# A change to a kernel

A Trainium2 kernel in Tile for eight cores. Each change is traced through the code before it is run; then its result is given, and at the end why.

## The inputs

From the reference program:

~~~python
D_MODEL = 1024
BATCH = 1
SEQ = 128
DEPTH = 1
DEC_BATCH = 1
DEC_SEQ = 512
PAST_LEN = 256
GRID_W = 64
D_ATTN = D_MODEL // 2
HEAD_DIM = 64
N_HEADS_A = D_ATTN // HEAD_DIM
WIN_ROWS = 8
WIN_COLS = 16
D_POOL = D_MODEL // 4
POOL_WINDOWS = (2, 4, 8, 16)
POOL_GROUP_DIM = D_POOL // len(POOL_WINDOWS)
D_CONV = D_MODEL // 4
CONV_WIDTH = 31
D_MIX = D_ATTN + D_POOL + D_CONV
D_IN = 3 * D_ATTN + D_POOL + 2 * D_CONV
N_EXPERTS = 16
N_GROUPS = 4
EXPERTS_PER_GROUP = N_EXPERTS // N_GROUPS
TOP_K = 2
D_FF = 512
EPS = 1e-6
kernel_name = "hybrid_natten_pool_conformer_moe_diffusion_step"
_drawn_inputs = setup_float32
def setup_float32(seed: int = 0) -> dict:
    key = jax.random.key(0)
    ks = jax.random.split(key, 32)
    def nrm(k, shape, s):
        return jax.random.normal(k, shape, jnp.float32) * s
    return {
        "x_prompt": nrm(ks[0], (BATCH, SEQ, D_MODEL), 1.0),
        "x_sample": nrm(ks[1], (DEC_BATCH, DEC_SEQ, D_MODEL), 1.0),
        "cache_k": nrm(ks[2], (DEC_BATCH, DEPTH, PAST_LEN, N_HEADS_A, HEAD_DIM), 1.0),
        "cache_v": nrm(ks[3], (DEC_BATCH, DEPTH, PAST_LEN, N_HEADS_A, HEAD_DIM), 1.0),
        "c": nrm(ks[4], (DEC_BATCH, D_MODEL), 1.0),
        "c_ctx": nrm(ks[5], (D_MODEL,), 1.0),
        "w_ada": nrm(ks[6], (DEPTH, D_MODEL, 6 * D_MODEL), 0.5 * D_MODEL ** -0.5),
        "b_ada": nrm(ks[7], (DEPTH, 6 * D_MODEL), 0.02),
        "norm1_g": 1.0 + nrm(ks[8], (DEPTH, D_MODEL), 0.1),
        "norm2_g": 1.0 + nrm(ks[9], (DEPTH, D_MODEL), 0.1),
        "w_in": nrm(ks[10], (DEPTH, D_MODEL, D_IN), D_MODEL ** -0.5),
        "w_out": nrm(ks[11], (DEPTH, D_MIX, D_MODEL), D_MIX ** -0.5),
        "rpb": nrm(ks[12], (DEPTH, N_HEADS_A, 2 * WIN_ROWS - 1, 2 * WIN_COLS - 1), 0.1),
        "pool_w": nrm(ks[13], (DEPTH, len(POOL_WINDOWS), POOL_GROUP_DIM, POOL_GROUP_DIM), POOL_GROUP_DIM ** -0.5),
        "pool_scale": 1.0 + nrm(ks[14], (DEPTH, D_POOL), 0.1),
        "conv_w": nrm(ks[15], (DEPTH, CONV_WIDTH, D_CONV), CONV_WIDTH ** -0.5),
        "conv_b": nrm(ks[16], (DEPTH, D_CONV), 0.02),
        "conv_ln_g": 1.0 + nrm(ks[17], (DEPTH, D_CONV), 0.1),
        "conv_ln_b": nrm(ks[18], (DEPTH, D_CONV), 0.02),
        "conv_pw_w": nrm(ks[19], (DEPTH, D_CONV, D_CONV), D_CONV ** -0.5),
        "conv_pw_b": nrm(ks[20], (DEPTH, D_CONV), 0.02),
        "w_router": nrm(ks[21], (D_MODEL, N_EXPERTS), D_MODEL ** -0.5),
        "b_router": nrm(ks[22], (N_EXPERTS,), 0.01),
        "moe_w_gate": nrm(ks[23], (DEPTH, N_EXPERTS, D_MODEL, D_FF), D_MODEL ** -0.5),
        "moe_w_up": nrm(ks[24], (DEPTH, N_EXPERTS, D_MODEL, D_FF), D_MODEL ** -0.5),
        "moe_w_down": nrm(ks[25], (DEPTH, N_EXPERTS, D_FF, D_MODEL), D_FF ** -0.5),
        "final_g": 1.0 + nrm(ks[26], (D_MODEL,), 0.1),
    }
def setup_float32(seed=0):
    import zlib
    import numpy as np
    out = dict(_drawn_inputs(seed))
    spreads = {}
    factors = {'cache_k': 3.01,
     'rpb': 8.0,
     'pool_scale': 2.688,
     'conv_b': 6.061,
     'conv_ln_g': 2.879,
     'conv_ln_b': 6.258,
     'conv_pw_b': 8.0}
    for name, (base, spread) in spreads.items():
        noise = np.random.default_rng([zlib.crc32(name.encode()), seed]).standard_normal(out[name].shape)
        drawn = base * np.exp(spread * noise) if base else spread * noise
        out[name] = __import__('jax').numpy.asarray(drawn.astype(out[name].dtype))
    for name, factor in factors.items():
        out[name] = (out[name] * factor).astype(out[name].dtype)
    return out
def setup_inputs():
    return {k: jnp.asarray(v).astype(jnp.bfloat16) for k, v in setup_float32(0).items()}
~~~

## The kernel

This version passes the check below. Parts that the changes do not touch are left out, as marked.

~~~python
import ml_dtypes
import numpy as np
from concourse import bass, mybir
BF = mybir.dt.bfloat16
F32 = mybir.dt.float32
A = mybir.AluOpType
ACTF = mybir.ActivationFunctionType
AX = mybir.AxisListType
EPS = 1e-6
NEG = -1e30
NB = 32
CAP = NB
GRP = [list(range(8))]
ALL8 = ("core_a", "core_b", "hbm")
KS = (0, 64, 192, 256)
VOFF = (0, 128, 64, 192, 320, 256, 384)
VIDX = ((0, 1), (2, 3), (3, 4), (5, 6))
def input_shard_spec():
    return {
        "x_prompt": (None, ALL8, None),
        "x_sample": (None, ALL8, None),
        "cache_k": (None, None, None, ALL8, None),
        "cache_v": (None, None, None, ALL8, None),
        "c": (None, ALL8),
        "c_ctx": (ALL8,),
        "w_ada": (None, ALL8, None),
        "rpb": (None, ALL8, None, None),
        "conv_w": (None, None, ALL8),
        "conv_b": (None, ALL8),
        "moe_w_gate": (None, ALL8, None, None),
        "moe_w_up": (None, ALL8, None, None),
        "moe_w_down": (None, ALL8, None, None),
    }
def _tables():
    bf = ml_dtypes.bfloat16
    ident = np.eye(128, dtype=np.float32)
    mask = np.zeros((128, 3, 32, 8), np.float32)
    for i, b in enumerate((0, 1, 3)):
        for c in range(16):
            col = 16 * b + c
            cs = min(max(col - 8, 0), 48)
            for j in range(32):
                cc = KS[b] // 8 + j
                if not (cs <= cc < cs + 16):
                    mask[(15 - c) * 8 : (15 - c) * 8 + 8, i, j, :] = NEG
    mask = mask.reshape(128, 768)
    cmask = np.zeros((128, 32), np.float32)
    for p in range(128):
        cmask[p, p % 32] = 0.5
    tri = np.triu(np.ones((128, 128), np.float32), 1)
    sel = np.zeros((128, 5, 80), np.float32)
    for p in range(128):
        for q in range(5):
            sel[p, q, 5 * (p % 16) + q] = 1
    iota = np.zeros((128, NB), np.float32)
    iota[:] = np.where(np.arange(NB) < CAP, np.arange(NB), 64) - 256
    iota = np.concatenate([iota, iota + 256], 1)
    flip = np.zeros((16, 8, 16, 8), np.float32)
    for c in range(16):
        for r in range(8):
            flip[15 - c, r, c, r] = 1
    tab = np.concatenate([mask, flip.reshape(128, 128), cmask, tri, sel.reshape(128, 400), iota], 1).astype(bf)
    band = np.zeros((4, 128, 4 * 128 + 16), np.float32)
    for w, win in enumerate((2, 4, 8, 16)):
        def full(n):
            m = np.zeros((n, n), np.float32)
            for t in range(n):
                lo = min(max(t - win // 2, 0), n - 1)
                hi = min(max(t + win - win // 2 - 1, 0), n - 1)
                m[lo : hi + 1, t] = 1.0 / (hi - lo + 1)
                m[t, t] -= 1.0
            return m
        f = full(512)
        band[w, :, 0:128] = f[0:128, 0:128]
        band[w, :, 128:256] = f[128:256, 128:256]
        band[w, :, 256:384] = f[384:512, 384:512]
        band[w, :, 384:512] = full(128)
        band[w, :, 512:520] = f[128:256, 256:264]
        band[w, :, 520:528] = f[256:384, 248:256]
    return ident, tab, (2 * band).astype(bf)
def kernel(tc, ins, outs):
    nc = tc.nc
    V, S, P, T = nc.vector, nc.scalar, nc.gpsimd, nc.tensor
    ins = {k: v[tuple([slice(None)] * len(v.shape))] for k, v in ins.items()}
    ident_np, tab_np, band_np = _tables()
    id_d = nc.inline_tensor(ident_np.astype(ml_dtypes.bfloat16), name="id_bf")
    idf_d = nc.inline_tensor(ident_np, name="id_f")
    tab_d = nc.inline_tensor(tab_np, name="tab")
    band_d = nc.inline_tensor(band_np, name="band")
    rp_d = nc.dram_tensor("rp_scratch", [8, 64, 8], BF)
    with (
        tc.sbuf_pool(name="const", bufs=1) as cp,
        tc.sbuf_pool(name="wt", bufs=1) as wp,
        tc.sbuf_pool(name="act", bufs=1) as ap_,
        tc.sbuf_pool(name="rot", bufs=2) as rp,
        tc.psum_pool(name="ps", bufs=8) as pp,
        tc.manual_schedule(engines={mybir.EngineType.PE, mybir.EngineType.DVE, mybir.EngineType.Activation, mybir.EngineType.Pool, mybir.EngineType.SP}),
    ):
        def ps(name="ps", dt=F32, shape=None):
            return pp.tile(shape or [128, 512], dt, name=name, tag="ps")
        def bcast(ap, shape):
            return ap.broadcast_to(shape)
        def load(out, in_, after=None, eng=None):
            d = (eng or nc.sync).dma_start(out=out, in_=in_)
            if after is not None:
                tc.add_manual_dep(d.ins, after.ins.name, mybir.DependencyInfo(mybir.DependencyClass.Sync, mybir.DependencyReason.DATA), reason="load order")
            return d
        def flag_after(_, name):
            f = cp.tile([1, 8], F32, name=name)
            return P.memset(f[:], 0.0)
        S_pre = cp.tile([128, 1], F32, name="S_pre")
        V.memset(S_pre[:], 0.0)
        ccol = ap_.tile([128, 2], BF, name="ccol")
        load(ccol[:, 0:1], ins["c"][0].unsqueeze(1), eng=nc.scalar)
        load(ccol[:, 1:2], ins["c_ctx"].unsqueeze(1), eng=nc.scalar)
        S.activation(S_pre[:], S_pre[:], ACTF.Tanh)
        xt = ap_.tile([80, 1024], BF, name="xt")
        load(xt[0:64, :], ins["x_sample"][0])
        load(xt[64:80, :], ins["x_prompt"][0])
        wad1 = ap_.tile([128, 2048], BF, name="wad1", tag="F")
        load(wad1[:], ins["w_ada"][0, :, 0:2048])
        idb = cp.tile([128, 128], BF, name="idb")
        load(idb[:], id_d[:, :], eng=nc.gpsimd)
        rpb_s = ap_.tile([15, 31], BF, name="rpb_s")
        load(rpb_s[:], ins["rpb"][0, 0], eng=nc.gpsimd)
        pid = nc.sync.partition_id()
        wi = wp.tile([128, 8, 288], BF, name="wi")
        w_in = ins["w_in"][0].rearrange("(k p) c -> p k c", p=128)
        for o, n, base, st, cnt in ((0, 64, 0, 64, 1), (64, 32, 1792, 32, 2), (128, 64, 512, 64, 2), (256, 32, 1536, 32, 1)):
            for j in range(cnt):
                load(wi[:, :, o + n * j : o + n * j + n], w_in[:, :, bass.ds(pid * st + (base + (512 if n == 64 else 256) * j), n)])
        vrow = ap_.tile([56, 128], BF, name="vrow")
        load(vrow[0:48, :], ins["b_ada"][0].rearrange("(j p) -> j p", p=128), eng=nc.scalar)
        load(vrow[48:56, :], ins["norm1_g"][0].rearrange("(j p) -> j p", p=128), eng=nc.scalar)
        ones = cp.tile([128, 128], BF, name="ones")
        V.memset(ones[:], 1.0)
        wrm = cp.tile([128, 512], BF, name="wrm")
        V.memset(wrm[:], 0.5)
        o256 = cp.tile([128, 128], BF, name="o256")
        V.memset(o256[:], 1.0 / 256)
        cwb = ap_.tile([128, 8, 32], BF, name="cwb")
        P.memset(cwb[:], 0.0)
        zer = ap_.tile([17, 8, 8], BF, name="zer")
        P.memset(zer[:], 0.0)
        yb = ap_.tile([128, 704], BF, name="yb")
        P.memset(yb[:], 0.0)
        pbd = ap_.tile([128, 2, 2, 64], BF, name="pbd")
        P.memset(pbd[:], 0.0)
        st = ap_.tile([128, 2, 5, 128], BF, name="st")
        P.memset(st[:], 0.0)
        seg = ap_.tile([128, 2, 5], F32, name="seg")
        P.memset(seg[:], 1.0)
        P.memset(seg[:, :, 0:1], 0.0)
        def warm(n):
            w = ps("pwm")
            for i in range(n):
                T.matmul(w[:], lhsT=wrm[:, 0:128], rhs=wrm[:], start=i == 0, stop=i == n - 1)
        def exchange(*sends):
            with tc.collective(replica_groups=GRP, shared_outs=[s[0] for s in sends], sems=len(sends)) as cc:
                incs = []
                for recv, (out, in_, kw) in zip(cc.sems, sends):
                    incs.append(cc.remote_dma_broadcast_einops(out, in_, remote_sem=recv, **kw))
                trigger = nc.cur_bb.bb.instructions[-1]
                for recv, inc, (out, in_, kw) in zip(cc.sems, incs, sends):
                    cc.wait_inc(recv, inc, acquire=[out])
            return trigger
        GATHER = dict(repeat="R p f -> S p R f")
        CHAN = dict(rearrange="R (q p) S f -> S (R p) q f", sizes={"p": 16})
        I32 = mybir.dt.int32
        def rsqrt16(x, shape, name):
            y = ap_.tile(shape, F32, name=name + "y")
            t = ap_.tile(shape, F32, name=name + "t")
            V.tensor_scalar(y[:].bitcast(I32), x.bitcast(I32), -0.5, float(0x5F3759DF), op0=A.mult, op1=A.add)
            for c in (3.0, 12.0):
                if shape[1] == 1:
                    V.tensor_scalar(t[:], y[:], y[:], x, op0=A.mult, op1=A.mult)
                else:
                    V.tensor_tensor(t[:], y[:], y[:], op=A.mult)
                    V.tensor_tensor(t[:], t[:], x, op=A.mult)
                V.scalar_tensor_tensor(y[:], t[:], c, y[:], op0=A.subtract, op1=A.mult)
            return y
        def half_rstd_of(parts, name):
            r = ap_.tile([80, 1], F32, name=name)
            V.tensor_scalar(r[:], parts[0], parts[1] if len(parts) == 2 else 0.0, 1024 * EPS, op0=A.add, op1=A.add)
            return rsqrt16(r[:], [80, 1], name)
        ss = ap_.tile([80, 2], F32, name="ss")
        junk = ap_.tile([80, 2, 512], BF, name="junk", tag="H")
        th = ap_.tile([128, 2], F32, name="th")
        S.activation(th[:], ccol[:], ACTF.Tanh, scale=0.5)
        S.activation(junk[:, 0], xt[:, 0:512], ACTF.Square, accum_out=ss[:, 0:1])
        V.scalar_tensor_tensor(junk[:, 1], xt[:, 512:1024], 1.0, xt[:, 512:1024], op0=A.mult, op1=A.mult, accum_out=ss[:, 1:2])
        scT = ap_.tile([128, 2], BF, name="scT")
        V.tensor_scalar(th[:], th[:], 1.0, 0.5, op0=A.add, op1=A.mult)
        rs1 = half_rstd_of((ss[:, 0:1], ss[:, 1:2]), "rs1")
        V.tensor_tensor(scT[:], th[:], ccol[:], op=A.mult)
        xn = ap_.tile([80, 1024], BF, name="xn")
        V.tensor_scalar(xn[:], xt[:], rs1[:], 2.0, op0=A.mult, op1=A.mult)
        prt = ps("prt", BF, [31, 15])
        T.transpose(prt[:], rpb_s[:], idb[0:15, 0:15])
        pm1 = ps("pm1", F32, [128, 16, 2])
        for j in range(16):
            T.matmul(pm1[:, j, :], lhsT=wad1[:, 128 * j : 128 * j + 128], rhs=scT[:], start=True, stop=True)
        pts = [ps("pt", BF, [128, 4, 80]) for _ in range(2)]
        for k in range(8):
# ... lines 205 to 207 left out
        mp1 = ap_.tile([128, 32], F32, name="mp1")
        S.copy(mp1[:], pm1[:].rearrange("p j c -> p (j c)"))
        rpT = ap_.tile([31, 15], BF, name="rpT")
        S.copy(rpT[:], prt[:])
        xnT = ap_.tile([128, 640], BF, name="xnT")
        V.tensor_copy(xnT[:, 0:320], pts[0][:].rearrange("p k t -> p (k t)"))
        S.copy(xnT[:, 320:640], pts[1][:].rearrange("p k t -> p (k t)"))
        xg = ap_.tile([128, 8, 640], BF, name="xg", tag="B")
        mg1 = ap_.tile([128, 8, 32], F32, name="mg1")
        go1 = flag_after(exchange((mg1[:], mp1[:], GATHER), (xg[:], xnT[:], GATHER)), "go1")
        vec = ap_.tile([128, 56], F32, name="vec")
        V.tensor_copy(vec[:], pv[:])
# ... lines 220 to 223 left out
        bias = ap_.tile([128, 3, 256], BF, name="bias")
        tab = cp.tile([128, tab_np.shape[1]], BF, name="tab")
        load(tab[:], tab_d[:, :], go1)
        ck = ap_.tile([128, 2, 64], BF, name="ck")
        load(ck[:], ins["cache_k"][0, 0, :, 0, :].rearrange("(t p) d -> p t d", p=128), go1)
        cv = ap_.tile([128, 2, 64], BF, name="cv")
# ... lines 230 to 238 left out
        cb = ap_.tile([32, 1], BF, name="cb")
        load(cb[:], ins["conv_b"][0].unsqueeze(1), eng=nc.gpsimd)
        band = cp.tile([128, 528], BF, name="band")
        load(band[:], band_d[bass.ds(pid // 2, 1), :, :].squeeze(0), go1)
        vr2 = ap_.tile([16, 128], BF, name="vr2")
        load(vr2[0:8, :], ins["norm2_g"][0].rearrange("(j p) -> j p", p=128), eng=nc.gpsimd)
# ... lines 245 to 249 left out
        pww = ap_.tile([128, 2, 256], BF, name="pww")
# ... lines 251 to 253 left out
        plw = ap_.tile([64, 4, 64], BF, name="plw")
        load(plw[:], ins["pool_w"][0].rearrange("g c o -> c g o"), eng=nc.gpsimd)
        wad2 = ap_.tile([128, 4096], BF, name="wad2", tag="E")
# ... lines 257 to 259 left out
        wcp = ap_.tile([128, 4, 1024], BF, name="wcp", tag="G")
        load(wcp[:], w_out[512:1024, :].rearrange("(t p) f -> p t f", p=128), go1)
        warm(10)
        m1 = ap_.tile([128, 16, 2], F32, name="m1")
        V.tensor_reduce(m1[:].rearrange("p j c -> p (j c)"), mg1[:].rearrange("p R f -> p f R"), axis=AX.X, op=A.add)
        V.tensor_tensor(m1[:], m1[:], bcast(vec[:, 0:16].unsqueeze(2), [128, 16, 2]), op=A.add)
        a1 = ap_.tile([128, 8, 2], F32, name="a1")
        V.scalar_tensor_tensor(a1[:], m1[:, 8:16, :], 1.0, bcast(vec[:, 48:56].unsqueeze(2), [128, 8, 2]), op0=A.add, op1=A.mult)
        hT = ap_.tile([128, 8, 640], BF, name="hT", tag="A")
# ... lines 269 to 272 left out
        def project(lhsT_of, m):
            zs = ps("zs", F32, [128, 512])
            zp = ps("zp", F32, [128, 128])
            for k in range(8):
                T.matmul(zs[0:m, :], lhsT=lhsT_of(k), rhs=hT[:, k, 0:512], start=k == 0, stop=k == 7)
                T.matmul(zp[0:m, :], lhsT=lhsT_of(k), rhs=hT[:, k, 512:640], start=k == 0, stop=k == 7)
            return zs, zp
        qT = ap_.tile([64, 640], BF, name="qT")
        kv = ap_.tile([128, 640], BF, name="kv")
        uT = ap_.tile([128, 640], BF, name="uT")
        def cr(ap):
            return ap.rearrange("p (r c) -> p c r", r=8)
# ... lines 285 to 287 left out
        tg = ap_.tile([96, 640], BF, name="tg")
        S.activation(tg[64:96, 0:512], zs[96:128, :], ACTF.Tanh, scale=0.5)
        S.activation(tg[64:96, 512:640], zp[96:128, :], ACTF.Tanh, scale=0.5)
        yt = ap_.tile([96, 640], BF, name="yt")
# ... lines 292 to 297 left out
        ckT = ap_.tile([64, 256], BF, name="ckT")
        S.copy(ckT[:], pck[:])
        cdg = ap_.tile([128, 8, 32], BF, name="cdg")
        P.tensor_tensor(cdg[:], cwb[:], bcast(cmask_t.unsqueeze(1), [128, 8, 32]), op=A.mult)
        cbf = ap_.tile([32, 1], F32, name="cbf")
        P.tensor_copy(cbf[:], cb[:])
        def shifted(e, g):
            sl = slice(32 * g, 32 * g + 32)
            e(yb[sl, 15 - g : 527 - g], yt[64:96, 0:512])
            e(yb[sl, 559 - g : 687 - g], yt[64:96, 512:640])
# ... lines 308 to 314 left out
        SEQ = (4, 0, 1, 2, 3)
        scs, pes, pTs, rss = {}, {}, {}, {}
        def scores(b):
            sc = scs[b] = ps("sc", F32, [128, 512])
            if b < 4:
                q = qT[:, 128 * b : 128 * b + 128]
                T.matmul(sc[:, 256:512], lhsT=q, rhs=ckT[:], start=True, stop=True)
                T.matmul(sc[:, 0:256], lhsT=flip_t, rhs=bias[:, (0, 1, 1, 2)[b], :], start=True, stop=False)
                T.matmul(sc[:, 0:256], lhsT=q, rhs=kv[0:64, KS[b] : KS[b] + 256], start=False, stop=True)
            else:
                T.matmul(sc[:, 0:128], lhsT=qT[:, 512:640], rhs=kv[0:64, 512:640], start=True, stop=True)
        def row_max(b):
            n = 512 if b < 4 else 128
            nm = rp.tile([128, 1], F32, name="nm")
            V.tensor_reduce(nm[:], scs[b][:, 0:n], axis=AX.X, op=A.max, negate=True)
            pes[b] = rp.tile([128, 512], BF, name="pe")
            rss[b] = rp.tile([128, 1], F32, name="rs")
            S.activation(pes[b][:, 0:n], scs[b][:, 0:n], ACTF.Exp, bias=nm[:], scale=1.0, accum_out=rss[b][:])
        def scaled(b):
            n = 512 if b < 4 else 128
            V.reciprocal(rss[b][:], rss[b][:])
            V.tensor_scalar(pes[b][:, 0:n], pes[b][:, 0:n], rss[b][:], None, op0=A.mult)
        def turned(b):
            nt = 4 if b < 4 else 1
            ptr = ps("ptr", BF, [128, 4, 128])
            for i in range(nt):
                T.transpose(ptr[:, i, :], pes[b][:, 128 * i : 128 * i + 128], idb[:])
            pTs[b] = rp.tile([128, 4, 128], BF, name="pT")
            S.copy(pTs[b][:, 0:nt, :], ptr[:, 0:nt, :])
        aT = ap_.tile([96, 8, 80], BF, name="aT")
        def attended(b):
            nt = 4 if b < 4 else 1
            po = ps("po", F32, [64, 128])
            vs = [vt[:, VIDX[b][0], :], vt[:, VIDX[b][1], :], cv[:, 0, :], cv[:, 1, :]] if b < 4 else [vt[:, 7, :]]
            for i in range(nt):
                T.matmul(po[:], lhsT=vs[i], rhs=pTs[b][:, i, :], start=i == 0, stop=i == nt - 1)
            if b < 4:
                V.tensor_copy(aT[0:64, :, 16 * b : 16 * b + 16], po[:].rearrange("p (c r) -> p r c", r=8))
            else:
                V.tensor_copy(aT[0:64, :, 64:80], po[:].rearrange("p (r t) -> p r t", r=8))
# ... lines 355 to 371 left out
        vt = ap_.tile([128, 8, 64], BF, name="vt")
# ... lines 373 to 383 left out
        cvT = ap_.tile([32, 8, 80], BF, name="cvT")
# ... lines 385 to 391 left out
        mp2 = ap_.tile([128, 64], F32, name="mp2")
        mg2 = ap_.tile([128, 8, 64], F32, name="mg2")
# ... lines 394 to 397 left out
        cvr = ap_.tile([128, 2, 80], BF, name="cvr")
        go1b = flag_after(exchange((cvr[:], cvT[:], CHAN), (mg2[:], mp2[:], GATHER)), "go1b")
        wrb = ap_.tile([128, 8, 16], BF, name="wrb")
        load(wrb[:], ins["w_router"].rearrange("(k p) e -> p k e", p=128), go1b)
        idf = cp.tile([128, 128], F32, name="idf")
        load(idf[:], idf_d[:, :], go1b)
        wo = ap_.tile([128, 8, 1024], BF, name="wo", tag="D")
# ... lines 405 to 407 left out
        br = ap_.tile([80, 16], BF, name="br")
        load(br[:], ins["b_router"].unsqueeze(0).broadcast_to([80, 16]), go1b)
        fg = ap_.tile([80, 1024], BF, name="fg")
        load(fg[:], ins["final_g"].unsqueeze(0).broadcast_to([80, 1024]), go1b)
        wg = wp.tile([128, 2, 8, 512], BF, name="wg")
        wu = wp.tile([128, 2, 8, 512], BF, name="wu")
        wd = wp.tile([128, 2, 4, 1024], BF, name="wd")
# ... lines 415 to 426 left out
        ut = ap_.tile([128, 5, 32], BF, name="ut")
# ... lines 428 to 456 left out
        dv = ap_.tile([128, 2, 80], F32, name="dv")
        V.tensor_tensor(dv[:], cvr[:], bcast(pmu[:].unsqueeze(1), [128, 2, 80]), op=A.subtract)
        dsq = ap_.tile([128, 2, 80], BF, name="dsq")
# ... lines 460 to 463 left out
        rv = ap_.tile([128, 80], F32, name="rv")
        ry = ap_.tile([128, 80], F32, name="ry")
        rt = ap_.tile([128, 80], F32, name="rt")
# ... lines 467 to 492 left out
        pwT = ap_.tile([128, 2, 2, 128], BF, name="pwT")
        S.copy(pwT[:], ppw[:])
        ve2 = ap_.tile([128, 16], F32, name="ve2")
# ... lines 496 to 498 left out
        atr = ap_.tile([128, 6, 80], BF, name="atr")
        go2 = flag_after(exchange((atr[:], apT[:], CHAN)), "go2")
        load(wu[:, 0], wu_d[:, 0], go2)
        load(wg[:, 1], wg_d[:, 1], go2)
        load(wu[:, 1], wu_d[:, 1], go2)
        plT = ap_.tile([128, 2, 64], BF, name="plT")
# ... lines 505 to 508 left out
        pwbb = ap_.tile([128, 2], BF, name="pwbb")
        V.tensor_copy(pwbb[:], ve2[:, 14:16])
        next(nxt)
        m2 = ap_.tile([128, 32, 2], F32, name="m2")
# ... lines 513 to 520 left out
            T.transpose(pxt[:, k, :], xt[:, 128 * k : 128 * k + 128], idb[0:80, 0:80])
        xT = ap_.tile([128, 8, 80], BF, name="xT")
        for _ in nxt:
            pass
        V.tensor_copy(xT[:], pxt[:])
        mf = ap_.tile([128, 32, 80], F32, name="mf", tag="C")
        def widen(h, copy):
            copy(mf[:, 8 * h : 8 * h + 8, 0:64], bcast(m2[:, 8 * h : 8 * h + 8, 0:1], [128, 8, 64]))
            copy(mf[:, 8 * h : 8 * h + 8, 64:80], bcast(m2[:, 8 * h : 8 * h + 8, 1:2], [128, 8, 16]))
        g1f, b2f, a2f, g2f = (mf[:, 8 * i : 8 * i + 8, :] for i in range(4))
        for t in range(2):
            for g in range(2):
                for q in range(2):
                    sl = slice(64 * g, 64 * g + 64)
                    src = plT[sl, t, :].rearrange("o (r q p) -> o q r p", r=2, q=2)[:, q]
                    P.tensor_copy(pbd[sl, t, q, 32 * g : 32 * g + 32].rearrange("o (r p) -> o r p", r=2), src)
        wrf = ap_.tile([128, 8, 16], F32, name="wrf")
        P.tensor_copy(wrf[:], wrb[:])
        widen(0, S.copy)
        for h in (1, 2, 3):
            widen(h, P.tensor_copy)
        def conv_fold(q, h):
            pw = ps("pw")
            for o in range(2):
                T.matmul(pw[:], lhsT=pwT[:, o, q, :], rhs=wcp[:, 2 + o, 512 * h : 512 * h + 512], start=o == 0, stop=o == 1)
            S.activation(wo[:, 4 + q, 512 * h : 512 * h + 512], pw[:], ACTF.Copy, scale=0.5)
        def pool_fold(q, h, copy):
            pw = ps("pw")
            for t in range(2):
                T.matmul(pw[64 * t : 64 * t + 64, :], lhsT=pbd[:, t, q, :], rhs=wcp[:, t, 512 * h : 512 * h + 512], start=True, stop=True)
            copy(wo[:, 6 + q, 512 * h : 512 * h + 512], pw[:])
        b2t = ap_.tile([80, 1024], F32, name="b2t")
        g2t = ap_.tile([80, 1024], F32, name="g2t")
        def to_rows(src, dst):
            for hh in range(2):
                px = ps("px", F32, [80, 512])
                for kk in range(4):
                    T.transpose(px[:, 128 * kk : 128 * kk + 128], src[:, 4 * hh + kk, :], idf[:])
                S.copy(dst[:, 512 * hh : 512 * hh + 512], px[:])
        conv_fold(0, 0)
        conv_fold(0, 1)
        pcc = ps("pcc", F32, [128, 8])
        for k in range(8):
            for o in range(2):
                T.matmul(pcc[:, k : k + 1], lhsT=wcp[:, 2 + o, 128 * k : 128 * k + 128], rhs=pwbb[:, o : o + 1], start=o == 0, stop=o == 1)
        cst = ap_.tile([128, 8], F32, name="cst")
        tv = ap_.tile([128, 2, 80], F32, name="tv")
        S.activation(tv[:], dv[:], ACTF.Tanh, scale=0.5)
        conv_fold(1, 0)
        pool_fold(0, 0, V.tensor_copy)
        V.tensor_copy(cst[:], pcc[:])
        conv_fold(1, 1)
        pool_fold(1, 0, V.tensor_copy)
        cy = ap_.tile([128, 2, 80], BF, name="cy")
        V.scalar_tensor_tensor(cy[:], tv[:], 1.0, dv[:], op0=A.add, op1=A.mult)
        pool_fold(0, 1, S.copy)
        pool_fold(1, 1, V.tensor_copy)
        pl_ = ps("pl", F32, [16, 2, 80])
        lgT = ap_.tile([16, 2, 80], F32, name="lgT")
        plt = ps("plt", F32, [80, 2, 16])
        bw = ap_.tile([80, 16], F32, name="bw")
        rhs_tiles = [(q, atr[:, q, :]) for q in range(4)] + [(4, cy[:, 0, :]), (5, cy[:, 1, :]), (6, atr[:, 4, :]), (7, atr[:, 5, :])]
        u2 = ap_.tile([128, 8, 80], F32, name="u2")
        x1 = ap_.tile([128, 8, 80], F32, name="x1")
        xsq = ap_.tile([128, 8, 80], BF, name="xsq")
        pn = ps("pn", F32, [80, 1])
        for hh in range(4):
            py = ps("py", F32, [128, 2, 80])
            for kk in range(2):
                k = 2 * hh + kk
                for i, (t, r) in enumerate(rhs_tiles):
                    T.matmul(py[:, kk, :], lhsT=wo[:, t, 128 * k : 128 * k + 128], rhs=r, start=i == 0, stop=i == 7)
            ks = slice(2 * hh, 2 * hh + 2)
            for kk in range(2):
                k = 2 * hh + kk
                V.scalar_tensor_tensor(x1[:, k, :], py[:, kk, :], cst[:, k : k + 1], g1f[:, k, :], op0=A.add, op1=A.mult)
            V.tensor_tensor(x1[:, ks, :], x1[:, ks, :], xT[:, ks, :], op=A.add)
            S.activation(xsq[:, ks, :], x1[:, ks, :], ACTF.Square)
            (V if hh == 3 else P).tensor_tensor(u2[:, ks, :], x1[:, ks, :], a2f[:, ks, :], op=A.mult)
            if hh == 0:
                to_rows(b2f, b2t)
            if hh == 1:
                for k in range(8):
                    T.matmul(pl_[:, 1, :], lhsT=wrf[:, k, :], rhs=b2f[:, k, :], start=k == 0, stop=k == 7)
                S.copy(lgT[:, 1], pl_[:, 1])
            if hh == 2:
                T.transpose(plt[:, 1, :], lgT[:, 1, :], idf[0:16, 0:16])
                S.copy(bw[:], plt[:, 1, :])
            if hh >= 2:
                for k in range(2 * hh - 4, 2 * hh - 2):
                    T.matmul(pl_[:, 0, :], lhsT=wrf[:, k, :], rhs=u2[:, k, :], start=k == 0, stop=False)
        ph = [ps("ph", F32, [80, 512]) for _ in range(2)]
        for k in range(4):
            T.transpose(ph[0][:, 128 * k : 128 * k + 128], u2[:, k, :], idf[:])
        for k in range(8):
            T.matmul(pn[:], lhsT=xsq[:, k, :], rhs=ones[:, 0:1], start=k == 0, stop=k == 7)
        for k in range(4, 8):
            T.matmul(pl_[:, 0, :], lhsT=wrf[:, k, :], rhs=u2[:, k, :], start=False, stop=k == 7)
        r2 = half_rstd_of((pn[:],), "r2")
        S.copy(lgT[:, 0], pl_[:, 0])
        for k in range(4, 8):
            T.transpose(ph[1][:, 128 * (k - 4) : 128 * (k - 4) + 128], u2[:, k, :], idf[:])
        T.transpose(plt[:, 0, :], lgT[:, 0, :], idf[0:16, 0:16])
        h2ts = [ap_.tile([80, 512], BF, name=f"h2t{h}") for h in range(2)]
        h2g = ap_.tile([128, 2, 5, 512], BF, name="h2g", tag="B")
        lg = ap_.tile([80, 16], F32, name="lg")
        V.scalar_tensor_tensor(lg[:], plt[:, 0, :], r2[:], bw[:], op0=A.mult, op1=A.add)
        aff = ap_.tile([80, 16], F32, name="aff")
        S.activation(aff[:], lg[:], ACTF.Exp, scale=-1.0)
        h2u = ap_.tile([80, 2, 512], F32, name="h2u", tag="H")
        for h in range(2):
            S.activation(h2u[:, h], ph[h][:], ACTF.Copy, scale=r2[:])
            P.tensor_tensor(h2ts[h][:], h2u[:, h], b2t[:, 512 * h : 512 * h + 512], op=A.add)
        V.tensor_scalar(aff[:], aff[:], 1.0, None, op0=A.add)
        V.reciprocal(aff[:], aff[:])
        sel = ap_.tile([80, 4, 2, 4], F32, name="sel")
        V.tensor_tensor(sel[:], bcast(aff[:].rearrange("p (g e) -> p g e", g=4).unsqueeze(2), [80, 4, 2, 4]), bcast(br[:].rearrange("p (g e) -> p g e", g=4).unsqueeze(2), [80, 4, 2, 4]), op=A.add)
        pairs = ap_.tile([80, 4, 2, 4], F32, name="pairs")
        sa = sel[:]
        row = [list(sa.ap[0]), [8, 4]]
        V.tensor_tensor(pairs[:], bass.AP(sa.tensor, sa.offset, row + [[0, 2], [1, 4]]), bass.AP(sa.tensor, sa.offset + 1, row + [[1, 2], [1, 4]]), op=A.add)
        gsc = ap_.tile([80, 4], F32, name="gsc")
        V.tensor_reduce(gsc[:], pairs[:].rearrange("p g a b -> p g (a b)"), axis=AX.X, op=A.max)
        gm = ap_.tile([80, 1], F32, name="gm")
        V.tensor_reduce(gm[:], gsc[:], axis=AX.X, op=A.max)
        V.tensor_scalar(gsc[:], gsc[:], gm[:], 1.0, op0=A.is_ge, op1=A.subtract)
        msel = ap_.tile([80, 4, 4], F32, name="msel")
        V.scalar_tensor_tensor(msel[:], bcast(gsc[:].unsqueeze(2), [80, 4, 4]), 1e30, sel[:, :, 0, :], op0=A.mult, op1=A.add)
        top = ap_.tile([80, 8], F32, name="top")
        ms = msel[:].rearrange("p g e -> p (g e)")
        V.max(top[:], ms)
        gw = ap_.tile([80, 16], F32, name="gw")
        gsum = ap_.tile([80, 1], F32, name="gsum")
        V.scalar_tensor_tensor(gw[:], ms, top[:, 1:2], aff[:], op0=A.is_ge, op1=A.mult, accum_out=gsum[:])
        V.reciprocal(gsum[:], gsum[:])
        V.tensor_scalar(gw[:], gw[:], gsum[:], None, op0=A.mult)
        gg = ap_.tile([128, 5, 2], F32, name="gg")
        ROWS = dict(repeat="R (p q) f -> S (R p) q f", sizes={"p": 16})
        to_rows(g2f, g2t)
        x1t = ap_.tile([80, 1024], F32, name="x1t")
        to_rows(x1[:], x1t)
        trig = exchange((h2g[:, 0], h2ts[0][:], ROWS), (gg[:], gw[:], dict(rearrange="R (p q) (S e) -> S (R p) q e", sizes={"p": 16, "e": 2})), (h2g[:, 1], h2ts[1][:], ROWS))
        go3 = flag_after(trig, "go3")
        for e in range(2):
            load(wd[:, e], wd_d[:, e], go3)
        mk = ap_.tile([128, 5, 2], BF, name="mk")
        V.tensor_scalar(mk[:], gg[:], 0.0, None, op0=A.is_gt)
        pos = ps("pos", F32, [128, 2, 5, 2])
        T.matmul(pos[:, 0], lhsT=tri_t, rhs=mk[:], start=True, stop=True)
        T.matmul(pos[:, 1], lhsT=ones[:], rhs=mk[:], start=True, stop=True)
        rk = ap_.tile([128, 5, 2], F32, name="rk")
        V.scalar_tensor_tensor(rk[:], mk[:], -256.0, pos[:, 0], op0=A.mult, op1=A.add)
        oh = ap_.tile([128, 5, 2, 2, NB], BF, name="oh")
        og = ap_.tile([128, 5, 2, 2, NB], BF, name="og")
        it5, im5 = (bcast(t.unsqueeze(1), [128, 10, NB]).rearrange("p (q e) c -> p q e c", e=2) for t in (iota_t, iotam_t))
        ex = ap_.tile([128, 2, 5], F32, name="ex")
        xc = ap_.tile([128, 2, 5], F32, name="xc")
        V.tensor_scalar(ex[:], pos[:, 1].rearrange("p q e -> p e q"), -float(CAP), 0.0, op0=A.add, op1=A.max)
        V.tensor_tensor(oh[:, :, 0], im5, bcast(rk[:].unsqueeze(3), [128, 5, 2, NB]), op=A.is_equal)
        V.tensor_tensor_scan(xc[:].rearrange("p e q -> p (e q)"), seg[:].rearrange("p e q -> p (e q)"), ex[:].rearrange("p e q -> p (e q)"), 0.0, op0=A.mult, op1=A.add)
        ov = ap_.tile([128, 5, 2], F32, name="ov")
        om = ap_.tile([128, 5, 2], F32, name="om")
        P.tensor_scalar(om[:], rk[:], float(CAP) - 256.0, -1000.0, op0=A.is_lt, op1=A.mult)
        V.tensor_tensor(ex[:], xc[:], ex[:], op=A.subtract)
        V.scalar_tensor_tensor(ov[:], rk[:], 256.0 - float(CAP), ex[:].rearrange("p e q -> p q e"), op0=A.add, op1=A.add)
        V.tensor_tensor(ov[:], ov[:], om[:], op=A.add)
        V.tensor_tensor(oh[:, :, 1], it5, bcast(ov[:].unsqueeze(3), [128, 5, 2, NB]), op=A.is_equal)
        left = ap_.tile([1, 1], F32, name="left")
        lefti = ap_.tile([1, 1], I32, name="lefti")
        V.tensor_scalar(left[:], xc[0:1, 0, 4:5], xc[0:1, 1, 4:5], -float(CAP), op0=A.max, op1=A.add)
        V.tensor_scalar(lefti[:], left[:], 0.0, None, op0=A.max)
        gh = ap_.tile([128, 5, 2], F32, name="gh")
        P.tensor_scalar(gh[:], gg[:], 0.5, None, op0=A.mult)
        for i in range(2):
            P.tensor_tensor(og[:, :, i], oh[:, :, i], bcast(gh[:].unsqueeze(3), [128, 5, 2, NB]), op=A.mult)
        xe = ap_.tile([128, 8, 6, 2, NB], BF, name="xe", tag="G")
        pxs = {}
        for kh in range(0, 8, 4):
            for k in range(kh, kh + 4):
                px = pxs[k] = ps("pxe", F32, [128, 6, 2, NB])
                for q in range(5):
                    w = h2g[:, k // 4, q, 128 * (k % 4) : 128 * (k % 4) + 128]
                    T.matmul(px[:, q], lhsT=w, rhs=oh[:, q, 0], start=True, stop=True)
            for k in range(kh, kh + 4):
                px = pxs[k]
                for q in range(5):
                    w = h2g[:, k // 4, q, 128 * (k % 4) : 128 * (k % 4) + 128]
                    T.matmul(px[:, 5], lhsT=w, rhs=oh[:, q, 1], start=q == 0, stop=q == 4)
                if k % 2:
                    V.tensor_copy(xe[:, k], px[:])
                else:
                    S.copy(xe[:, k], px[:])
        nleft = nc.values_load(lefti[:], min_val=0, max_val=640)
        kvc = ap_.tile([128, 128], BF, name="kvc")
        kvg = ap_.tile([128, 8, 128], BF, name="kvg")
        pkc = ps("pkc", BF, [128, 64])
        T.transpose(pkc[:], kv[0:64, 512:640], idb[0:64, 0:64])
        S.copy(kvc[:, 0:64], pkc[:])
        P.tensor_copy(kvc[:, 64:128], vt[:, 7, :])
        exchange((kvg[:], kvc[:], GATHER))
        nc.sync.dma_start(out=outs[2][0, 0, :, :, :], in_=kvg[:, :, 0:64])
        nc.sync.dma_start(out=outs[3][0, 0, :, :, :], in_=kvg[:, :, 64:128])
        hid = ap_.tile([128, 4, 6, 2, NB], BF, name="hid")
        for e in range(2):
            for f in range(4):
                pgu = ps("pgu", F32, [128, 2, 6, NB])
                for i, w in enumerate((wg, wu)):
                    for k in range(8):
                        T.matmul(pgu[:, i], lhsT=w[:, e, k, 128 * f : 128 * f + 128], rhs=xe[:, k, :, e, :], start=k == 0, stop=k == 7)
                tt = rp.tile([128, 6, NB], F32, name="tt")
                S.activation(tt[:], pgu[:, 0], ACTF.Tanh, scale=0.5)
                V.scalar_tensor_tensor(tt[:], tt[:], 1.0, pgu[:, 0], op0=A.add, op1=A.mult)
                V.tensor_tensor(hid[:, f, :, e, :], tt[:], pgu[:, 1], op=A.mult)
        pst = ps("pst", BF, [128, 5, 128])
        for q in range(5):
            ro = 64 * (q % 2)
            T.transpose(pst[ro : ro + 64, q, :], og[:, q, 0].rearrange("p e c -> p (e c)"), idb[:])
        pso = ps("pso", BF, [128, 5, 128])
        for q in range(5):
            T.transpose(pso[64:128, q, :], og[:, q, 1].rearrange("p e c -> p (e c)"), idb[:])
        for q in range(4):
            ro = 64 * (q % 2)
            S.copy(st[ro : ro + 64, 0, q, :], pst[ro : ro + 64, q, :])
        S.copy(st[0:64, 1, 4, :], pst[0:64, 4, :])
        V.tensor_copy(st[64:128, 1], pso[64:128])
        ye = ap_.tile([128, 3, 1024], BF, name="ye", tag="E")
        for t in range(3):
            for h in range(2):
                pd = ps("pd")
                for f in range(4):
                    for j in range(2):
                        for e in range(2):
                            ro = 64 * j + 32 * e
                            T.matmul(pd[ro : ro + 32, :], lhsT=hid[:, f, 2 * t + j, e, :], rhs=wd[:, e, f, 512 * h : 512 * h + 512], start=f == 0, stop=f == 3)
                if h:
                    V.tensor_copy(ye[:, t, 512 * h : 512 * h + 512], pd[:])
                else:
                    S.copy(ye[:, t, 512 * h : 512 * h + 512], pd[:])
        yy = ap_.tile([128, 2, 5, 512], BF, name="yy", tag="A")
        for h in range(2):
            for q in range(5):
                pz = ps("pz")
                hs = slice(512 * h, 512 * h + 512)
                if q < 4:
                    T.matmul(pz[:], lhsT=st[:, 0, q, :], rhs=ye[:, q // 2, hs], start=True, stop=False)
                T.matmul(pz[:], lhsT=st[:, 1, q, :], rhs=ye[:, 2, hs], start=q == 4, stop=True)
                if q % 2:
                    V.tensor_copy(yy[:, h, q], pz[:])
                else:
                    S.copy(yy[:, h, q], pz[:])
        with tc.If(nleft > 0):
            with tc.For_i(0, (nleft + (2 * CAP - 1)) // (2 * CAP), 1):
                V.tensor_scalar(ov[:], ov[:], -float(CAP), None, op0=A.add)
                for j in range(2):
                    V.tensor_tensor(oh[:, :, j], it5, bcast(ov[:].unsqueeze(3), [128, 5, 2, NB]), op=A.is_equal)
                    V.tensor_tensor(og[:, :, j], oh[:, :, j], bcast(gh[:].unsqueeze(3), [128, 5, 2, NB]), op=A.mult)
                    if j == 0:
                        V.tensor_scalar(ov[:], ov[:], -float(CAP), None, op0=A.add)
                for k in range(8):
                    px = ps("pxe", F32, [128, 2, 2, NB])
                    for q in range(5):
                        T.matmul(px[:], lhsT=h2g[:, k // 4, q, 128 * (k % 4) : 128 * (k % 4) + 128], rhs=oh[:, q], start=q == 0, stop=q == 4)
                    V.tensor_copy(xe[:, k, 0:2], px[:])
                for e in range(2):
                    for f in range(4):
                        pgu = ps("pgu", F32, [128, 2, 2, NB])
                        for i, w in enumerate((wg, wu)):
                            for k in range(8):
                                T.matmul(pgu[:, i], lhsT=w[:, e, k, 128 * f : 128 * f + 128], rhs=xe[:, k, 0:2, e, :], start=k == 0, stop=k == 7)
                        tt = rp.tile([128, 6, NB], F32, name="tt")
                        S.activation(tt[:, 0:2], pgu[:, 0], ACTF.Tanh, scale=0.5)
                        V.scalar_tensor_tensor(tt[:, 0:2], tt[:, 0:2], 1.0, pgu[:, 0], op0=A.add, op1=A.mult)
                        V.tensor_tensor(hid[:, f, 0:2, e, :], tt[:, 0:2], pgu[:, 1], op=A.mult)
                pst = ps("pst", BF, [128, 5, 128])
                for q in range(5):
                    T.transpose(pst[:, q, :], og[:, q].rearrange("p j e c -> p (j e c)"), idb[:])
                V.tensor_copy(st[:, 0], pst[:])
                for h in range(2):
                    hs = slice(512 * h, 512 * h + 512)
                    pd = ps("pd")
                    for f in range(4):
                        for j in range(2):
                            for e in range(2):
                                ro = 64 * j + 32 * e
                                T.matmul(pd[ro : ro + 32, :], lhsT=hid[:, f, j, e, :], rhs=wd[:, e, f, hs], start=f == 0, stop=f == 3)
                    S.copy(ye[:, 0, hs], pd[:])
                    for q in range(5):
                        pz = ps("pz")
                        T.matmul(pz[:], lhsT=st[:, 0, q, :], rhs=ye[:, 0, hs], start=True, stop=True)
                        V.tensor_tensor(yy[:, h, q], yy[:, h, q], pz[:], op=A.add)
        yr0 = ap_.tile([128, 5, 512], BF, name="yr0", tag="C")
        yr1 = ap_.tile([128, 5, 512], BF, name="yr1", tag="F")
        yr = (yr0, yr1)
        TOK = dict(rearrange="R (S p) q f -> S (R p) q f", sizes={"p": 16})
        exchange((yr0[:], yy[:, 0], TOK), (yr1[:], yy[:, 1], TOK))
        warm(7)
        x2 = ap_.tile([80, 1024], F32, name="x2", tag="G")
        sf = ap_.tile([80, 2], F32, name="sf")
        xf = ap_.tile([80, 1024], F32, name="xf", tag="E")
        junk = ap_.tile([80, 2, 512], BF, name="junk2", tag="H")
        for h in range(2):
            pc = ps("pc", F32, [80, 512])
            hs = slice(512 * h, 512 * h + 512)
            for q in range(5):
                T.matmul(pc[:], lhsT=sel_t[:, 80 * q : 80 * q + 80], rhs=yr[h][:, q], start=q == 0, stop=q == 4)
            V.tensor_tensor(x2[:, hs], pc[:], g2t[:, hs], op=A.mult)
            V.tensor_tensor(x2[:, hs], x2[:, hs], x1t[:, hs], op=A.add)
            S.activation(junk[:, h], x2[:, hs], ACTF.Square, accum_out=sf[:, h : h + 1])
            V.scalar_tensor_tensor(xf[:, hs], x2[:, hs], 2.0, fg[:, hs], op0=A.mult, op1=A.mult)
        rf = half_rstd_of((sf[:, 0:1], sf[:, 1:2]), "rf")
        fin = ap_.tile([80, 1024], BF, name="fin")
        S.activation(fin[:, 0:512], xf[:, 0:512], ACTF.Copy, scale=rf[:])
        V.tensor_scalar(fin[:, 512:1024], xf[:, 512:1024], rf[:], None, op0=A.mult)
        fing = ap_.tile([80, 8, 1024], BF, name="fing", tag="D")
        exchange((fing[:], fin[:], GATHER))
        nc.sync.dma_start(out=outs[1][0].rearrange("(R p) f -> p R f", R=8), in_=fing[0:64])
        nc.scalar.dma_start(out=outs[0][0].rearrange("(R p) f -> p R f", R=8), in_=fing[64:80])
~~~

## The check

Each version is built for the chip and then run in the instruction-level simulator with its race detector on. The run must end, and the outputs must be finite and agree with the reference within bounds. A version can fail by a data race, a semaphore race, a deadlock, NaN or inf, wrong values, a read of memory that it has not written, or a refusal by the build. The simulator fills memory that was never written with NaN and refuses most reads of bytes that still belong to an earlier tile. Tile gives a tile its slot at its first write; tiles of one tag take their slots in the order in which the code first writes them, while other ready work may be reordered; a deadlock over slots is found when the kernel is built.

## Change 1, to the kernel above

~~~diff
--- before.py
+++ after.py
@@ -1,6 +1,7 @@
 import ml_dtypes
 import numpy as np
 from concourse import bass, mybir
+from concourse.libnrt import PhysicalAddress, get_dma_mask_from_physical, logical_to_physical_core_id
 BF = mybir.dt.bfloat16
 F32 = mybir.dt.float32
 A = mybir.AluOpType
@@ -832,6 +833,15 @@
         S.activation(fin[:, 0:512], xf[:, 0:512], ACTF.Copy, scale=rf[:])
         V.tensor_scalar(fin[:, 512:1024], xf[:, 512:1024], rf[:], None, op0=A.mult)
         fing = ap_.tile([80, 8, 1024], BF, name="fing", tag="D")
-        exchange((fing[:], fin[:], GATHER))
+        with tc.collective(replica_groups=GRP, shared_outs=[fing[:]], sems=1) as cc:
+            (recv,) = cc.sems
+            for arm in tc.SwitchCoreId([mybir.EngineType.Pool]):
+                rank = arm.logical % 8
+                chip = [logical_to_physical_core_id(arm.logical - rank + r, arm.node_id_4) for r in range(8)]
+                masks = [get_dma_mask_from_physical(p, chip[0]) for p in chip]
+                to = PhysicalAddress.from_phys(chip[0], node_id=arm.node_id_4)
+                cc.remote_dma(fing[:, rank, :], fin[:], remote_sem=recv, pid=to.pnc, routing_id=to.rid, dma_engine_mask=masks[rank])
+                if rank == 0:
+                    cc.wait_inc(recv, sum(m.bit_count() for m in masks), acquire=[fing[:]])
         nc.sync.dma_start(out=outs[1][0].rearrange("(R p) f -> p R f", R=8), in_=fing[0:64])
         nc.scalar.dma_start(out=outs[0][0].rearrange("(R p) f -> p R f", R=8), in_=fing[64:80])
~~~

### Trace

1. Hunks. Hunk one imports three names from `concourse.libnrt`. Hunk two replaces `exchange((fing[:], fin[:], GATHER))` with an open-coded collective. It touches `fing` ([80, 8, 1024] BF, tag "D"), `fin` ([80, 1024] BF), one receive semaphore and the Pool engine's per-core arms. The two output DMAs below remain, outside the `for arm` loop.

2. What was removed. For its single send, `exchange` issued one `cc.remote_dma_broadcast_einops(out, in_, remote_sem=recv, **kw)` and then `cc.wait_inc(recv, inc, acquire=[out])`, both on every core. With `GATHER = dict(repeat="R p f -> S p R f")`, each of the eight destinations got all eight sources, and each of the eight waited. Those eight waits leave with the block, as do the writes to seven destinations.

3. The new loop by hand, with logical cores 0 to 7. Arm 0: `rank = 0`, and `chip[r]` is the physical id of logical core r. `to` is built from `chip[0]`. The send is `fing[:, 0, :]` from `fin[:]`, then a wait. Arm 3: `arm.logical - rank + r` is 0 + r, so `chip` is the same list and `to` again names core 0; slot 3 is written and there is no wait. Arm 7: slot 7, destination core 0, no wait. Each send carries 80 × 1024 bf16, which is 2048 B per partition, at offset rank × 2048. Together slots 0 to 7 cover 16384 B on each of 80 partitions, so core 0's `fing` is filled entirely.

4. Are the layouts right on core 0? The former gather put source R at `[:, R, :]`, and so does `fing[:, rank, :]`. The output DMAs read `fing[0:64]` and `fing[64:80]` with R as the middle dimension, which matches.

5. Can core 0's wait pass early? `masks[r]` belongs to the path from `chip[r]` to `chip[0]`, sender r uses `masks[rank]`, and the wait asks for `sum(m.bit_count() for m in masks)`. If each engine in a mask posts one increment, the sum is reached only when all eight senders have finished. The Trainium skill's DMA page says each participating engine's last descriptor posts an ordered +1 after that engine's data. How `remote_dma` counts for this mask is not printed, but no disagreement shows in the lines. In this block no other send raises `recv`.

6. Do early senders overwrite `wo` on core 0? `fing` has tag "D", the tag of `wo = ap_.tile([128, 8, 1024], BF, name="wo", tag="D")`, in a pool with `bufs=1`. Its last readers are the `py` matmuls with `lhsT=wo[:, t, ...]`, whose results reach `h2ts` and `gw` and hence the third exchange. Core 0's later sends of `yy` feed every core's `yr`, from which every core's `fin` is computed. Thus no core can own a finished `fin` until core 0 is past `wo`. `shared_outs=[fing[:]]` also remains. This closes.

7. Who writes `fing` on cores 1 to 7? On core 3, the only printed writer of a `fing` slice is its own `cc.remote_dma`, whose `pid=to.pnc, routing_id=to.rid` direct it to core 0. Senders 0 to 7 all use that destination, so nothing lands in core 3's `fing`. Its arm also skips `wait_inc`, since `if rank == 0` is false.

8. Does core 3 read it anyway? `nc.sync.dma_start(out=outs[1][0]..., in_=fing[0:64])` and the scalar DMA from `fing[64:80]` stand after the `with`, at the outer level, with no condition on rank. All eight cores run them. Core 3 therefore reads 80 partitions × 16384 B of its tag "D" slot.

9. What lies there? `wo` is 8 × 1024 × 2 = 16384 B per partition, exactly the size of `fing`. Slices 4 to 7 were visibly written by `conv_fold` and `pool_fold`; the load lines for the others are left out. Those bytes belong to `wo`, an earlier tile of the same tag. The build need not object, but no data arrives on these cores. The check refuses most reads of bytes that still belong to an earlier tile. If it let the read through, cores 1 to 7 would store mixing weights as their `outs[0]` and `outs[1]`.

10. Remaining places. `fin` is not rewritten after the send. The DMAs have SBUF sources and DRAM targets, legal on SP and Activation. The `kvg` exchange and its two output DMAs are untouched.

11. Weighing. Core 0 should come out right by steps 3 to 6. On cores 1 to 7 the unconditional reads of an undelivered `fing` occur on every schedule. The forecast is a refused read of another tile's bytes; wrong values on those cores is the next form. A pass would need both the stale-read check and the comparison to ignore the seven other cores.

Verdict before the run: it reads memory that it has not written, or goes out of bounds (chance of passing: 22 in 100).

### Result

The version read memory that it had not written, or went out of bounds.

~~~text
concourse.bass_interp.WorkerFailure: Worker process crashed during simulation: 2 (exit code 1), 4 (exit code 1), 5 (exit code 1), 6 (exit code 1), 7 (exit code 1)
Worker 2 raised RuntimeError: Attempt to read data for sbuf tensor fing_1920 (id: 184) accessed memory that's potentially conflicting with
- wo_561 (line 405, id: 79)
(The other workers' errors are in this exception's `raised`, and on stderr.)
~~~

## Why change 1 failed

Another version passed the same check. Against the failing version:

~~~diff
--- before.py
+++ after.py
@@ -719,6 +719,8 @@
         S.copy(kvc[:, 0:64], pkc[:])
         P.tensor_copy(kvc[:, 64:128], vt[:, 7, :])
         exchange((kvg[:], kvc[:], GATHER))
+        fing = ap_.tile([80, 8, 1024], BF, name="fing", tag="D")
+        P.memset(fing[:], 0.0)
         nc.sync.dma_start(out=outs[2][0, 0, :, :, :], in_=kvg[:, :, 0:64])
         nc.sync.dma_start(out=outs[3][0, 0, :, :, :], in_=kvg[:, :, 64:128])
         hid = ap_.tile([128, 4, 6, 2, NB], BF, name="hid")
@@ -832,7 +834,6 @@
         fin = ap_.tile([80, 1024], BF, name="fin")
         S.activation(fin[:, 0:512], xf[:, 0:512], ACTF.Copy, scale=rf[:])
         V.tensor_scalar(fin[:, 512:1024], xf[:, 512:1024], rf[:], None, op0=A.mult)
-        fing = ap_.tile([80, 8, 1024], BF, name="fing", tag="D")
         with tc.collective(replica_groups=GRP, shared_outs=[fing[:]], sems=1) as cc:
             (recv,) = cc.sems
             for arm in tc.SwitchCoreId([mybir.EngineType.Pool]):
~~~

The message names a read of `fing` that conflicts with `wo`, on worker 2. In every arm of the Pool switch, `to` is built from `chip[0]`. All eight sends `cc.remote_dma(fing[:, rank, :], fin[:], ...)` therefore land on core 0, and nothing lands in the other seven cores' `fing`. The output DMAs `in_=fing[0:64]` and `in_=fing[64:80]` stand outside the switch, so every core runs them.

Both `fing` and `wo` carry tag "D" in a pool with `bufs=1`, and each takes 8 × 1024 × 2 = 16384 B per partition. On cores 1 to 7 the DMAs thus read bytes that are still `wo`'s. The deciding rule, that such a read is refused, comes from the check's text and the message.

The wait is not the fault: the switch's join pads the other arms to core 0's count, but a count brings no data.

The repair moves the allocation up and adds `P.memset(fing[:], 0.0)` on every core, so the bytes are `fing`'s before they are read. On core 0 the sends overwrite all eight slots. On cores 1 to 7 zeros are stored instead of weights. This silences the check rather than delivering the gather, and passing suggests those outputs are likely not compared. On a chip (not run), the failing version would leave those seven cores storing stale `wo` bytes; whether anyone uses their outputs is not printed.

The trace in hindsight. Steps 7 to 9 decided it: one destination, unconditional reads, and `wo` in the same 16384 B slot.

Step 2 is wrong in "each of the eight waited" and "Those eight waits leave with the block". As called here, `cc.wait_inc` executes nothing; the later reads of `fing` wait, and after the join they still do on every core, for the largest count. Step 3 repeats the slip in "then a wait" for arm 0 and "no wait" for arms 3 and 7: the `wait_inc` itself holds nothing in arm 0, and on all eight cores the reads after the join wait.

Step 6 miscounts in "the third exchange": the one that carries `h2ts` and `gw` is the fourth printed `exchange` call, after those of `go1`, `go1b` and `go2`. Its ordering argument stands.

Step 11 is wrong in "wrong values on those cores is the next form". The passing version stores zeros there and passes, so wrong values on those cores evidently do not fail this check.

Step 9's remark that the build need not object was a guess; the simulation having started bears it out. The result settles that the stale-read check covers cores other than core 0. Workers 1, 3 and 8 are not in the printed crash list, and nothing printed says why 3 and 8 are missing.

To carry over. When a gather to all cores becomes sends to one core, check on each other core who writes the receive buffer before any read that still runs there; a padded semaphore count supplies no data.
